# A change to a kernel

A Trainium2 kernel in Tile for eight cores. Each change is traced through the code before it is run; then its result is given, and at the end why.

## The inputs

From the reference program:

~~~python
D_MODEL = 1024
BATCH = 1
SEQ = 256
DEPTH = 2
N_BRANCH = 4
D_BRANCH = 256
S5_GROUP = 16
S5_GROUPS = D_BRANCH // S5_GROUP
S5_STATE = 64
HEAD_DIM = 64
FOX_HEADS = D_BRANCH // HEAD_DIM
SB_HEADS = D_BRANCH // HEAD_DIM
Q_BLOCK = 128
CONV_WIDTH = 31
D_FF = 2816
N_EXPERTS = 8
TOP_K = 2
D_FF_EXPERT = 2816
N_DENSE = (DEPTH + 1) // 2
N_MOE = DEPTH // 2
EPS = 1e-6
N_S5_IN = D_BRANCH
N_FOX_QKV = 3 * D_BRANCH
N_FOX_F = FOX_HEADS
N_CONV_IN = 2 * D_BRANCH
N_SB_QKV = 3 * D_BRANCH
N_GATES = N_BRANCH * D_MODEL
D_PROJ = N_S5_IN + N_FOX_QKV + N_FOX_F + N_CONV_IN + N_SB_QKV + N_GATES
SPLIT_POINTS = [N_S5_IN,
                N_S5_IN + N_FOX_QKV,
                N_S5_IN + N_FOX_QKV + N_FOX_F,
                N_S5_IN + N_FOX_QKV + N_FOX_F + N_CONV_IN,
                N_S5_IN + N_FOX_QKV + N_FOX_F + N_CONV_IN + N_SB_QKV]
kernel_name = "hybrid_s5_fox_conformer_stickbreak_moe"
~~~

The reference program's inputs, by name, type and shape, before any split over the cores:

~~~text
x: bfloat16 [1, 256, 1024]
g_mix: bfloat16 [2, 1024]
w_in: bfloat16 [2, 1024, 6404]
b_forget: bfloat16 [2, 4]
fox_q_gain: bfloat16 [2, 64]
fox_k_gain: bfloat16 [2, 64]
sb_q_gain: bfloat16 [2, 64]
sb_k_gain: bfloat16 [2, 64]
s5_lam_re: bfloat16 [2, 16, 64]
s5_lam_im: bfloat16 [2, 16, 64]
s5_log_dt: bfloat16 [2, 16]
s5_b_re: bfloat16 [2, 16, 64, 16]
s5_b_im: bfloat16 [2, 16, 64, 16]
s5_c_re: bfloat16 [2, 16, 16, 64]
s5_c_im: bfloat16 [2, 16, 16, 64]
s5_d: bfloat16 [2, 256]
s5_w_glu: bfloat16 [2, 256, 256]
conv_w: bfloat16 [2, 31, 256]
conv_b: bfloat16 [2, 256]
conv_ln_g: bfloat16 [2, 256]
conv_ln_b: bfloat16 [2, 256]
w_branch: bfloat16 [2, 4, 256, 1024]
w_out: bfloat16 [2, 1024, 1024]
g_ffn: bfloat16 [2, 1024]
ffn_w1: bfloat16 [1, 1024, 2816]
ffn_w3: bfloat16 [1, 1024, 2816]
ffn_w2: bfloat16 [1, 2816, 1024]
router_w: bfloat16 [1, 1024, 8]
router_b: bfloat16 [1, 8]
moe_w1: bfloat16 [1, 8, 1024, 2816]
moe_w3: bfloat16 [1, 8, 1024, 2816]
moe_w2: bfloat16 [1, 8, 2816, 1024]
~~~

## The kernel

This version passes the check below. Parts that the changes do not touch are left out, as marked.

~~~python
import math
import numpy as np
from concourse import mybir
import concourse.bass as bass
F32 = mybir.dt.float32
F16 = mybir.dt.float16
BF = mybir.dt.bfloat16
AF = mybir.ActivationFunctionType
OP = mybir.AluOpType
AX = mybir.AxisListType
C8 = ("core_a", "core_b", "hbm")
RG = [list(range(8))]
EPS = 1e-6
NEG = -1e30
MAGIC = 12582912.0
TWO_PI = 6.283185307179586
GELU_C = 0.7978845608028654
def input_shard_spec():
    return {
        "w_branch": (None, None, None, C8),
        "w_out": (None, None, C8),
        "ffn_w1": (None, None, C8),
# ... lines 23 to 40 left out
    def __init__(self, ap):
        self.ap = ap
    def __getitem__(self, i):
        return self.ap[i]
def kernel(tc, ins, outs):
    nc = tc.nc
    ins = {k: v[:] for k, v in ins.items()}
    V, S, P, T = nc.vector, nc.scalar, nc.gpsimd, nc.tensor
# ... lines 49 to 51 left out
    CAP = 96
    import contextlib
    with contextlib.ExitStack() as st:
# ... lines 55 to 58 left out
        psum = st.enter_context(tc.psum_pool(name="psum", bufs=7))
        psw = st.enter_context(tc.psum_pool(name="psw", bufs=1))
        def ps(shape, dt=F32):
            full = psum.tile([128, 2048 // mybir.dt.size(dt)], dt, name="ps", tag="ps")
            n = 1
            for s in shape[1:]:
                n *= s
            ap = full[0:shape[0], 0:n]
            if len(shape) == 3:
                ap = ap.rearrange("p (a b) -> p a b", a=shape[1])
            if len(shape) == 4:
                ap = ap.rearrange("p (a b c) -> p a b c", a=shape[1], b=shape[2])
            return ap
        TAGS = {"f1": ([128, 256], F32, 6), "f2": ([128, 2, 256], F32, 2), "h1": ([128, 256], F16, 5), "h2": ([128, 2, 256], F16, 8)}
        def tr(shape, dt=F32, tag=None, bufs=None):
            n = 1
            for x in shape[1:]:
                n *= x
            if n in (256, 512) and tag not in ("mse", "RB") and dt in (F32, F16, BF):
                key = ("f" if dt == F32 else "h") + str(n // 256)
                full = tmp.tile([128, n], dt, name=key, tag=key, bufs=TAGS[key][2])
                ap = full[0:shape[0], :]
                if len(shape) == 3:
                    ap = ap.rearrange("p (a b) -> p a b", a=shape[1])
                return AP_(ap)
            return tmp.tile(shape, dt, name=tag or "tr", tag=tag or ("tr%s_%s" % ("x".join(map(str, shape[1:])), mybir.dt.size(dt))), **({"bufs": bufs} if bufs else {}))
        wsrc = const.tile([128, 512], F16, name="wsrc")
        nc.vector.memset(wsrc[:], 0.0)
        wdst = psw.tile([128, 512], F32, name="wdst")
        def warm(n):
            for _ in range(n):
                T.matmul(wdst[:], wsrc[:, 0:128], wsrc[:], start=True, stop=True)
        class Bulk:
            ahead = 2.2
            def __init__(self):
                self.hist, self.queue = [], []
            def cost(self, ap):
                n = 2
                for x in ap.shape:
                    n *= x
                return max(n / 336e3 * (1 if ap.shape[-1] >= 256 else 2), 0.02)
            def dma_start(self, **kw):
                d = nc.sync.dma_start(**kw)
                t = 0.0
                for e, c in reversed(self.hist):
                    t += c
                    if t > self.ahead:
                        self.after(d, e)
                        break
                self.hist.append((d, self.cost(kw["out"])))
                return d
            def after(self, d, e):
                tc.add_manual_dep(d.ins, e.ins.name, mybir.DependencyInfo(mybir.DependencyClass.Sync, mybir.DependencyReason.DATA), reason="pace")
            def pump(self, n, gate=None):
                for kw in self.queue[:n]:
                    d = self.dma_start(**kw)
                    if gate is not None:
                        self.after(d, gate)
                        gate = None
                del self.queue[:n]
        class Later:
            def dma_start(self, **kw):
                bulk.queue.append(kw)
# ... lines 122 to 124 left out
        xtok = act.tile([128, 2, 1024], BF, name="xtok", tag="xk")
# ... lines 126 to 128 left out
        ones = const.tile([128, 128], F32, name="ones")
        V.memset(ones[:], 1.0)
        ident = const.tile([128, 128], F32, name="ident")
        P.affine_select(out=ident[:], in_=ones[:], pattern=[[-1, 128]], compare_op=OP.is_equal, fill=0.0, base=0, channel_multiplier=1)
        identb = const.tile([128, 128], BF, name="identb")
        V.tensor_copy(identb[:], ident[:])
        rowsA = const.tile([16, 128], BF, name="rowsA")
        S.dma_start(out=rowsA[:], in_=ins["g_mix"].rearrange("l (k p) -> (l k) p", p=128))
        rowsB = const.tile([16, 128], BF, name="rowsB")
        V.memset(rowsB[:], 0.0)
        cvn = const.tile([32, 2, 32], BF, name="cvn")
        V.memset(cvn[:], 0.0)
        bfg = const.tile([128, 2], BF, name="bfg")
# ... lines 142 to 146 left out
        pc = const.tile([128, 16], F32, name="pc")
        rowsL = const.tile([4, 128], BF, name="rowsL")
        ldt = const.tile([128, 2], BF, name="ldt")
        P.dma_start(out=rowsL[0:2, :], in_=ins["s5_lam_re"].rearrange("l g p -> l (g p)"))
        P.dma_start(out=rowsL[2:4, :], in_=ins["s5_lam_im"].rearrange("l g p -> l (g p)"))
# ... lines 152 to 154 left out
        bnat = const.tile([128, 2, 2, 16], BF, name="bnat")
        cnat = const.tile([32, 2, 2, 2, 64], BF, name="cnat")
        for a, nm in ((0, "s5_b_re"), (1, "s5_b_im")):
            P.dma_start(out=bnat[:, a, :, :], in_=ins[nm].rearrange("l j p h -> (j p) l h"))
        tvec = const.tile([128, 256], F32, name="tvec")
# ... lines 160 to 164 left out
        P.dma_start(out=rowsB[8:10, 0:32], in_=ins["s5_d"])
        P.dma_start(out=rowsB[10:12, 0:32], in_=ins["conv_b"])
# ... lines 167 to 170 left out
        P.dma_start(out=bfg[96:97, :], in_=ins["b_forget"].rearrange("l h -> h l"), allow_slow_non_contiguous=True)
        P.dma_start(out=pc[:], in_=tab[bass.ds(pid, 1), :].to_broadcast([128, 16]))
        NMO = 12
# ... lines 174 to 177 left out
        def load_up(f, tiles=None, eng=later):
            for i, (lst, src) in enumerate(((mw1, w1src), (mw3, w3src))):
                if tiles is None:
                    t = wts.tile([128, 8, 256], BF, name="mo", tag="mo", bufs=NMO)[:]
                else:
                    t = tiles[i]
                for hk in range(2):
                    eng.dma_start(out=t[:, 4 * hk:4 * hk + 4, :], in_=src[:, 4 * hk:4 * hk + 4, 256 * f:256 * f + 256])
                lst.append(t)
        class Mixed:
            def __init__(self, eng):
                self.eng, self.n, self.big = eng, 0, []
            def dma_start(self, **kw):
                self.eng.dma_start(**kw)
                self.n += 1
                if self.n % 2 == 0 and self.big:
                    self.eng.dma_start(**self.big.pop(0))
            def rest(self):
                for kw in self.big:
                    self.eng.dma_start(**kw)
        class Take:
            def __init__(self, lst):
                self.lst = lst
            def dma_start(self, **kw):
                self.lst.append(kw)
        def load_mix(l, eng):
            w = wts.tile([128, 8, 1024], BF, name="wp%d" % l, tag="A")
            src = ins["w_in"][l].rearrange("(k p) c -> p k c", p=128)
            def ld(dst, base, width):
                return eng.dma_start(out=w[:, :, dst:dst + width], in_=src[:, :, bass.ds(base, width)])
# ... lines 208 to 221 left out
        def load_mix2(l, eng):
            wg = wts.tile([128, 2, 256], BF, name="wg%d" % l, tag="wg")
            wb = wts.tile([128, 4, 128], BF, name="wb%d" % l, tag="wb")
# ... lines 225 to 229 left out
            wa = wts.tile([128, 4, 128], BF, name="wa%d" % l, tag="wa")
            for a, n in ((0, 1), (1, 3)):
                eng.dma_start(out=wa[64 * a:64 * a + 64, :, :], in_=ins["w_branch"][l, n].rearrange("(h p) c -> p h c", p=64))
            wo = wts.tile([128, 8, 128], BF, name="wo%d" % l, tag="wo")
            for hk in (slice(0, 4), slice(4, 8)):
                eng.dma_start(out=wo[:, hk, :], in_=ins["w_out"][l].rearrange("(k p) c -> p k c", p=128)[:, hk])
            wgp = wts.tile([128, 2, 2, 128], BF, name="wgp%d" % l, tag="wgp")
            return (wg, wgp), wb, wa, wo
        xown = act.tile([128, 2, 128], BF, name="xown")
# ... lines 239 to 244 left out
        rowsC = const.tile([24, 128], BF, name="rowsC")
# ... lines 246 to 249 left out
        fw = wts.tile([128, 8704], BF, name="fw", tag="B")
# ... lines 251 to 260 left out
        rwb = const.tile([128, 8, 9], BF, name="rwb")
# ... lines 262 to 264 left out
        rbb = const.tile([128, 9], BF, name="rbb")
# ... lines 266 to 268 left out
        GA = const.tile([128, 16], F32, name="GA")
        V.tensor_copy(GA[:], gp)
        xs = act.tile([128, 256], F32, name="xs0", tag="xs", bufs=2)
        XH = act.tile([128, 8, 256], F16, name="xh0", tag="xtA")
        XL = act.tile([128, 8, 256], F16, name="xl0", tag="mgaA")
        ssq = const.tile([128, 2], F32, name="ssq")
        junk = act.tile([128, 1024], BF, name="junk", tag="x2b")
        mhalf = const.tile([128, 2], F32, name="mhalf")
        V.memset(mhalf[:], -0.5)
        GL = const.tile([128, 4], F32, name="GL")
# ... lines 279 to 287 left out
        def xhs():
            for k in range(8):
                V.tensor_scalar(XH[:, k, :], pts[k // 4][:, k % 4, :], GA[:, k:k + 1], None, OP.mult)
        def xls(ks):
            for k in ks:
                V.scalar_tensor_tensor(XL[:, k, :], pts[k // 4][:, k % 4, :], GA[:, k:k + 1], XH[:, k, :], OP.mult, OP.subtract)
        rs0 = const.tile([128, 2], F32, name="rs0")
        V.tensor_copy(GL[:], gpb0)
        lre, lim = GL[:, 0:2], GL[:, 2:4]
        dt = const.tile([128, 2], F32, name="dt")
        S.activation(dt[:], ldt[:], AF.Exp)
        mag = const.tile([128, 2], F32, name="mag")
        ph = const.tile([128, 2], F32, name="ph")
        t0 = const.tile([128, 12, 2], F32, name="t0")
# ... lines 302 to 306 left out
        phn = const.tile([128, 2], F32, name="phn")
# ... lines 308 to 310 left out
        CT = const.tile([128, 2, 256], F16, name="CT")
        ST = const.tile([128, 2, 2, 256], F16, name="ST")
        CS1 = const.tile([128, 2, 2], F32, name="CS1")
        SC = 6.283185
        pms = [ps([128, 256]), ps([128, 256])]
        RB0 = tr([128, 256], F16, tag="RB")
        mone = const.tile([128, 1], F32, name="mone")
        V.memset(mone[:], -1.0)
        def kcoef(l, V=V):
            L = slice(l, l + 1)
# ... lines 321 to 327 left out
            if V is P:
                P.tensor_tensor(t0[:, 4, L], t0[:, 3, L], mone[:], OP.pow)
            else:
                V.reciprocal(t0[:, 4, L], t0[:, 3, L])
# ... lines 332 to 336 left out
            V.tensor_tensor(t0[:, 6, L], t0[:, 1, L], lim[:, L], OP.mult)
            V.tensor_tensor(t0[:, 5, L], t0[:, 5, L], t0[:, 6, L], OP.subtract)
            V.tensor_tensor(t0[:, 8, L], t0[:, 5, L], t0[:, 4, L], OP.mult)
        hpi = const.tile([128, 1], F32, name="hpi")
        V.memset(hpi[:], 1.5707963)
        ys_ = []
        ca = const.tile([128, 2], F32, name="ca")
        def angle(l):
            y = tr([128, 256], tag="angy")
            V.tensor_scalar(y[:], tvec[:], ph[:, l:l + 1], None, OP.mult)
            n1 = tr([128, 256], tag="angn")
            V.tensor_scalar(n1[:], y[:], MAGIC, None, OP.add)
            V.scalar_tensor_tensor(y[:], n1[:], MAGIC, y[:], OP.subtract, OP.subtract)
            ys_.append(y)
        def small_trig(l):
            y = ys_[l]
            S.activation(CS1[:, 1, l:l + 1], y[:, 1:2], AF.Sin, scale=-SC)
            S.activation(ca[:, l:l + 1], y[:, 1:2], AF.Abs)
            S.activation(CS1[:, 0, l:l + 1], ca[:, l:l + 1], AF.Sin, scale=-SC, bias=hpi[:])
        def big_trig(l):
            y = ys_[l]
            S.activation(ST[:, l, 0, :], y[:], AF.Sin, scale=-SC)
            S.activation(ST[:, l, 1, :], y[:], AF.Sin, scale=SC)
            S.activation(y[:], y[:], AF.Abs)
            S.activation(CT[:, l, :], y[:], AF.Sin, scale=-SC, bias=hpi[:])
# ... lines 362 to 364 left out
        big_trig(0)
        V.tensor_scalar(ssq[:], ssq[:], 1.0 / 1024, EPS, OP.mult, OP.add)
        P.tensor_tensor(rs0[:], ssq[:], mhalf[:], OP.pow)
        angle(1)
        small_trig(1)
        big_trig(1)
        kcoef(0)
        bm = const.tile([128, 32], F32, name="bm")
# ... lines 373 to 376 left out
        onesb = const.tile([128, 128], BF, name="onesb")
        P.memset(onesb[:], 1.0)
        identh = const.tile([128, 128], F16, name="identh")
        P.tensor_copy(identh[:], ident[:])
        blk = const.tile([128, 128], F32, name="blk")
# ... lines 382 to 384 left out
        epsc = const.tile([128, 4], F32, name="epsc")
        P.memset(epsc[:, 0:1], EPS)
        P.memset(epsc[:, 1:2], 1.0)
        rel = const.tile([128, 256], F32, name="rel")
        P.iota(rel[:], pattern=[[1, 256]], base=0, channel_multiplier=-1, allow_small_or_imprecise_dtypes=True)
        i4 = const.tile([128, 32], F32, name="i4")
        for g in range(4):
            P.tensor_copy(i4[32 * g:32 * g + 32, :], ident[0:32, 0:32])
        BB, CC, CW, DD = [], [], [], []
        def s5_consts(l):
            s5_a(l)
            s5_b(l)
        SB = {}
        def s5_a(l, then=None):
            kim = t0[:, 8, l:l + 1]
            bb = const.tile([128, 2, 32], F32, name="bbn%d" % l)
# ... lines 401 to 404 left out
            for j in range(2):
                sl = slice(64 * j, 64 * j + 64)
                V.scalar_tensor_tensor(bb[sl, 0, 16 * j:16 * j + 16], bnat[sl, 0, l, :], t0[sl, 7, l:l + 1], u1[sl, 0, :], OP.mult, OP.subtract)
                V.scalar_tensor_tensor(bb[sl, 1, 16 * j:16 * j + 16], bnat[sl, 1, l, :], t0[sl, 7, l:l + 1], u1[sl, 1, :], OP.mult, OP.add)
            bt = const.tile([32, 2, 128], F16, name="bt%d" % l)
# ... lines 410 to 422 left out
        def s5_b(l):
            pcx, pw = SB[l]
            ct = const.tile([128, 2, 32], F16, name="ct%d" % l)
# ... lines 426 to 428 left out
            dd = const.tile([32, 32], F16, name="dd%d" % l)
            P.tensor_scalar(dd[:], ident[0:32, 0:32], GB[0:32, 8 + l:9 + l], 0.0, OP.mult, OP.add)
            DD.append(dd)
            wc = const.tile([128, 8], F32, name="wc%d" % l)
# ... lines 433 to 437 left out
            cw = const.tile([128, 8, 32], F16, name="cw%d" % l)
            P.tensor_tensor(cw[:], i4[:].unsqueeze(1).to_broadcast([128, 8, 32]), wc[:].unsqueeze(2).to_broadcast([128, 8, 32]), OP.mult)
            CW.append(cw)
        onesln = const.tile([128, 1], F16, name="onesln")
        P.memset(onesln[:], 1.0 / 256)
        oneslnb = const.tile([128, 1], BF, name="oneslnb")
        P.memset(oneslnb[:], 1.0 / 256)
        mfox = const.tile([128, 256], BF, name="mfox")
        msb = const.tile([128, 256], BF, name="msb")
        bfn = const.tile([128, 2], F32, name="bfn")
        V.memset(bfn[64:96, :], 0.0)
        V.tensor_copy(bfn[96:97, :], bfg[96:97, :])
        GB = const.tile([128, 16], F32, name="GB")
        GC = const.tile([128, 24], F32, name="GC")
        rw = const.tile([128, 8, 18], F16, name="rw")
        tri = const.tile([128, 128], F16, name="tri")
        iot = const.tile([128, CAP], F16, name="iot")
        def late_consts():
            kcoef(1, P)
            P.affine_select(out=tri[:], in_=ones[:], pattern=[[1, 128]], compare_op=OP.is_gt, fill=0.0, base=0, channel_multiplier=-1)
            P.iota(iot[:], pattern=[[1, CAP]], base=0, channel_multiplier=0, allow_small_or_imprecise_dtypes=True)
        def late_consts2():
            s5_consts(1)
        def rw_consts():
# ... lines 462 to 470 left out
            V.tensor_tensor(sel[:], rwb[:], gb, OP.mult)
            V.tensor_tensor(rw[:, :, 9:18], sel[:], rw[:, :, 0:9], OP.subtract)
            diag = act.tile([128, 8, 128], F16, name="diag", tag="xn")
            for k in range(8):
# ... lines 475 to 477 left out
        def scale_ffn():
            for k in range(8):
                V.tensor_scalar(fr1[:, k, :], fw1[:, k, :], GC[:, k:k + 1], None, OP.mult)
            for k in range(7):
                V.tensor_scalar(fr3[:, k, :], fw3[:, k, :], GC[:, k:k + 1], None, OP.mult)
        def scale_ffn2():
            for k in range(7, 8):
                V.tensor_scalar(fr3[:, k, :], fw3[:, k, :], GC[:, k:k + 1], None, OP.mult)
        def buf(shape, name, tag, dt=F16):
            return act.tile(shape, dt, name=name, tag=tag)
        G1 = [buf([128, 4, 256], "g1_%d" % l, "g1_%d" % l) for l in range(2)]
        YAG = [buf([128, 8, 128], "yag%d" % l, "yag%d" % l) for l in range(2)]
# ... lines 490 to 492 left out
        sem_i = [0]
        def bcast(cc, out_ap, in_ap, pattern, sem=None, a2a=False):
            if sem is None:
                sem = cc.sems[sem_i[0]]
                sem_i[0] += 1
            return sem, cc.remote_dma_broadcast_einops(out_ap, in_ap, remote_sem=sem, **({"rearrange": pattern} if a2a else {"repeat": pattern}))
        def allgather(cc, o, i, pattern="R p f -> S p R f", a2a=False):
            sem, n = bcast(cc, o, i, pattern, a2a=a2a)
            cc.wait_inc(sem, n, acquire=[o])
        def root(pq, scale, half=F32):
            ln = tr([128, 256], tag="lnt")
            S.activation(ln[:], pq, AF.Ln, scale=scale, bias=epsc[:, 0:1])
            mse = tr([128, 256], tag="mse")
            V.tensor_scalar(mse[:], pq, scale, EPS, OP.mult, OP.add)
            RB = tr([128, 256], half, tag="RB")
            S.activation(RB[:], ln[:], AF.Exp, scale=-0.5)
            return mse, RB
        def root0():
            for i, q in ((0, rs0), (1, ssq)):
                for j in range(2):
                    T.matmul(pms[i][:, 128 * j:128 * j + 128], q[:, j:j + 1].to_broadcast([128, 128]), ident[:], start=True, stop=True)
            V.tensor_copy(RB0[:], pms[0])
            o_ = tr([128, 256], tag="mse")
            S.copy(o_[:], pms[1])
            return o_, RB0
        def early_consts():
            gpb = ps([128, 16], BF)
            T.transpose(gpb, rowsB[:], identb[0:16, 0:16])
            V.tensor_copy(GB[:], gpb)
            V.tensor_scalar(GB[:, 4:6], GB[:, 4:6], 0.125, None, OP.mult)
        def mid_consts():
            gpc = ps([128, 24], BF)
            T.transpose(gpc, rowsC[:], identb[0:24, 0:24])
            V.tensor_copy(GC[:], gpc)
            po = ps([128, 256], BF)
            for j in range(2):
                T.transpose(po[:, 128 * j:128 * j + 128], xown[:, j, :], identb[:])
            V.tensor_copy(xs[:], po)
        def sumsq(XT, then=None):
            x2 = act.tile([128, 8, 256], BF, name="x2", tag="x2b")
            V.tensor_tensor(x2[:, 0:5, :], XT[:, 0:5, :], XT[:, 0:5, :], OP.mult)
            S.activation(x2[:, 5:8, :], XT[:, 5:8, :], AF.Square)
            if then:
                then()
            pq = ps([128, 256])
            for k in range(8):
                T.matmul(pq, onesb[:], x2[:, k, :], start=(k == 0), stop=(k == 7))
            return pq
        def scale_mix(l, W):
            Wf = W[:].bitcast(F16)
            WH = wts.tile([128, 8, 256], F16, name="wh%d" % l, tag="wh")
            WL = wts.tile([128, 8, 256], F16, name="wl%d" % l, tag="wl")
            for k in range(8):
                g = GA[:, 8 * l + k:8 * l + k + 1]
                S.activation(WH[:, k, :], W[:, k, 0:256], AF.Copy, scale=g)
                V.tensor_scalar(Wf[:, k, 384:481], W[:, k, 384:481], g, None, OP.mult)
            def low(ks):
                for k in ks:
                    g = GA[:, 8 * l + k:8 * l + k + 1]
                    V.scalar_tensor_tensor(WL[:, k, :], W[:, k, 0:256], g, WH[:, k, :], OP.mult, OP.subtract)
            return Wf, WH, WL, low
        def mixer(cc, l, xs, X, Wn, Wv, qkt, pqs, M2, ex, fills, hook):
            wg, wb, wa, wo = M2
            fr = slice(96, 97)
            qk = [ps([128, 256]) for _ in range(2)]
            def proj_qk(a, i):
                Wq, Xq = qkt[i]
                for k in range(8):
                    T.matmul(qk[a], Wq[:, k, 128 * a:128 * a + 128], Xq[:, k, :], start=(i == 0 and k == 0), stop=(i == 1 and k == 7))
            pd = ps([97, 256])
            for k in range(8):
                T.matmul(pd, Wn[:, k, 384:481], X[:, k, :], start=(k == 0), stop=(k == 7))
            mse, RB = pqs()
            XN = act.tile([128, 8, 256], F16, name="xn%d" % l, tag="xn")
            if l:
                for k in range(8):
                    P.tensor_scalar(XN[:, k, :], X[:, k, :], GA[:, 8 * l + k:8 * l + k + 1], 0.0, OP.mult, OP.add)
            proj_qk(0, 0)
            proj_qk(1, 0)
# ... lines 572 to 581 left out
            P.memset(us[:, 0:32], 0.0)
            ff = tr([128, 3, 256], tag="ff", bufs=1)
            P.tensor_scalar(ff[fr, 0, :], pn[fr, :], bfn[fr, l:l + 1], -1.0, OP.add, OP.mult)
            XS = XN if l else X
            def xn(hs):
                for h in hs:
                    P.tensor_tensor(XN[:, 2 * h:2 * h + 2, :], XS[:, 2 * h:2 * h + 2, :], RB[:].unsqueeze(1).to_broadcast([128, 2, 256]), OP.mult)
            xn(range(4))
            pbu = ps([128, 2, 256])
            pbs = ps([128, 2, 256])
            for a in range(2):
                T.matmul(pbu[:, a, :], BB[l][:, a, :], u16[:], start=True, stop=True)
            for a in range(2):
                T.matmul(pbs[:, a, :], BB[l][:, 1 - a, :], u16[:], start=True, stop=True)
            tb = tr([64, 256], tag="tb")
            V.tensor_scalar(tb[32:64, :], pn[64:96, :], -40.0, None, OP.max)
            S.activation(tb[32:64, :], tb[32:64, :], AF.Exp, scale=-1.0)
            S.activation(tb[32:64, :], tb[32:64, :], AF.Ln, bias=epsc[32:64, 1:2])
# ... lines 600 to 618 left out
            for a in range(2):
                pbk[a] = ps([128, 256])
                T.matmul(pbk[a], blk[:], nrm[a][:], start=True, stop=True)
            def norm(a):
                s1 = tr([128, 256], tag="s1")
                V.scalar_tensor_tensor(s1[:], mse[:], EPS, pbk[a], OP.mult, OP.add)
                S.activation(s1[:], s1[:], AF.Ln)
                S.activation(s1[:], s1[:], AF.Exp, scale=-0.5)
                nrm[a] = s1
# ... lines 628 to 631 left out
            def scan(a):
                V.tensor_tensor_scan(w[:, a, :], mag[:, l:l + 1].to_broadcast([128, 256]), m1[:, a, :], 0.0, OP.mult, OP.add)
# ... lines 634 to 644 left out
            e1 = act.tile([32, 2, 256], F16, name="e1_%d" % l, tag="e1", bufs=1)
# ... lines 646 to 660 left out
            V.tensor_tensor(pp[:], w[:], cosb, OP.mult)
            S.activation(ff[fr, 1, :], ff[fr, 0, :], AF.Abs)
            S.activation(ff[fr, 1, :], ff[fr, 1, :], AF.Exp, scale=-1.0)
            S.activation(ff[fr, 1, :], ff[fr, 1, :], AF.Ln, bias=epsc[fr, 1:2])
            QQ = tr([128, 128], tag="QQ")
            V.scalar_tensor_tensor(QQ[:], qk[0][:, bass.ds(vpid, 128)], GB[:, 4 + l:5 + l], nrm[0][:, bass.ds(vpid, 128)], OP.mult, OP.mult)
            KK = tr([128, 256], tag="KK")
            V.scalar_tensor_tensor(KK[:], qk[1], GB[:, 6 + l:7 + l], nrm[1][:], OP.mult, OP.mult)
            V.scalar_tensor_tensor(ff[fr, 0, :], ff[fr, 0, :], 0.0, ff[fr, 1, :], OP.max, OP.add)
            y5 = ps([32, 256])
            T.matmul(y5, DD[l][:], u16[:], start=True, stop=False)
            warm(3)
            T.matmul(y5, CC[l][:, 0, :], pq[:, 1, :], start=False, stop=False)
            T.matmul(y5, CC[l][:, 1, :], pq[:, 0, :], start=False, stop=False)
            T.matmul(y5, CC[l][:, 0, :], pp[:, 0, :], start=False, stop=False)
            T.matmul(y5, CC[l][:, 1, :], pp[:, 1, :], start=False, stop=True)
            y2 = tr([32, 256], tag="y2")
            S.activation(y2[:], y5, AF.Square)
            pz = ps([128, 256])
            T.matmul(pz, identb[:], msb[:], start=True, stop=False)
            pf = ps([128, 256])
            T.matmul(pf, identb[:], mfox[:], start=True, stop=False)
            T.matmul(pz, QQ[64:128, :], KK[64:128, :], start=False, stop=True)
            T.matmul(pf, QQ[0:64, :], KK[0:64, :], start=False, stop=False)
            tz = tr([128, 256], tag="tz")
            V.tensor_scalar(tz[:], pz, 40.0, None, OP.min)
            V.tensor_tensor_scan(ff[fr, 2, :], ff[fr, 0, :], ff[fr, 0, :], 0.0, OP.add, OP.bypass)
            V.scalar_tensor_tensor(y2[:], y2[:], 1.0 / 0.044715, y5, OP.add, OP.mult)
            V.tensor_scalar(y2[:], y2[:], -40.0 / (2.0 * GELU_C * 0.044715), None, OP.max)
            vt = act.tile([128, 2, 128], F16, name="vt%d" % l, tag="vt")
            pv = ps([128, 2, 128])
            for j in range(2):
                for k in range(8):
                    T.matmul(pv[:, j, :], XN[:, k, 128 * j:128 * j + 128], Wv[:, k, 256:384], start=(k == 0), stop=(k == 7))
            T.matmul(pf, ones[fr, :], ff[fr, 2, :], start=False, stop=True, tile_position=(96, 0))
            cc.wait_inc(sem6, n6, acquire=[g1[:, 2:4, :]])
            cu = g1[:, 2:4, :]
            c2 = tr([128, 2, 256], BF, tag="c2")
            S.activation(c2[:], cu, AF.Square)
            pst = ps([128, 2, 2])
            for i, src, on in ((0, cu, onesln), (1, c2, oneslnb)):
                for h in range(2):
                    for k in range(2):
                        T.matmul(pst[:, i, h:h + 1], src[:, k, 128 * h:128 * h + 128], on[:], start=(k == 0), stop=(k == 1))
            S.activation(tz[:], tz[:], AF.Exp)
            S.activation(tz[:], tz[:], AF.Ln, bias=epsc[:, 1:2])
            S.activation(tz[:], tz[:], AF.Exp, scale=-1.0)
            nm = tr([128, 1], tag="nm")
            V.tensor_reduce(nm[:], pf, AX.X, OP.max, negate=True)
            pr = tr([128, 256], F16, tag="pr")
            sm = tr([128, 1], tag="sm")
            S.activation(pr[:], pf, AF.Exp, bias=nm[:], accum_out=sm[:])
            S.copy(vt[:], pv)
            tg = act.tile([128, 4, 256], F16, name="tg%d" % l, tag="tg")
            pgs = [None, None]
            def gate(n):
                if n % 2 == 0:
                    pgs[n // 2] = ps([128, 2, 256])
                for k in range(8):
                    T.matmul(pgs[n // 2][:, n % 2, :], Wv[:, k, 512 + 128 * n:640 + 128 * n], XN[:, k, :], start=(k == 0), stop=(k == 7))
            gate(0)
            S.activation(y2[:], y2[:], AF.Exp, scale=-2.0 * GELU_C * 0.044715)
            S.activation(y2[:], y2[:], AF.Ln, bias=epsc[0:32, 1:2])
            S.activation(y2[:], y2[:], AF.Exp, scale=-1.0)
            sta = tr([128, 4, 2], tag="sta")
            stb = tr([128, 2, 2], F16, tag="stb")
            V.tensor_copy(sta[:, 0:2, :], pst)
            V.tensor_tensor(sta[:, 2, :], sta[:, 0, :], sta[:, 0, :], OP.mult)
            V.tensor_tensor(sta[:, 1, :], sta[:, 1, :], sta[:, 2, :], OP.subtract)
            V.tensor_scalar(sta[:, 1, :], sta[:, 1, :], 0.0, EPS, OP.max, OP.add)
            P.tensor_tensor(sta[:, 2, :], sta[:, 1, :], mhalf[:], OP.pow)
            R = tr([128, 257], tag="R", bufs=1)
            P.memset(R[:, 256:257], 1.0)
            V.tensor_tensor_scan(R[:, 255::-1], tz[:, ::-1], tz[:, ::-1], 1.0, OP.mult, OP.bypass)
            V.reciprocal(sm[:], sm[:])
            pr2 = tr([128, 256], F16, tag="pr2")
            V.tensor_scalar(pr2[:], pr[:], sm[:], None, OP.mult)
            V.tensor_copy(stb[:, 0, :], sta[:, 2, :])
            V.scalar_tensor_tensor(stb[:, 1, :], sta[:, 0, :], -1.0, sta[:, 2, :], OP.mult, OP.mult)
            az = tr([128, 256], F16, tag="az")
            V.tensor_tensor(az[:], R[:, 1:257], R[:, 0:256], OP.subtract)
            pab = ps([128, 2, 256])
            for i in range(2):
                for h in range(2):
                    T.matmul(pab[:, i, 128 * h:128 * h + 128], stb[:, i, h:h + 1].to_broadcast([128, 128]), identh[:], start=True, stop=True)
            pabh = tr([128, 2, 256], F16, tag="pabh")
            S.copy(pabh[:], pab)
# ... lines 748 to 750 left out
            for a, src in ((0, pr2), (1, az)):
# ... lines 752 to 755 left out
                V.tensor_copy(sT[:], pT)
                sTs.append(sT)
                if a == 0:
                    d = V.tensor_tensor(e1[:, 0, :], y5, y2[:], OP.mult)
                    hook("s5", d)
                    sem5 = None
                    n5 = 0
                    for j in range(2):
                        sem5, n = bcast(cc, g1[:, j, :], e1[16 * j:16 * j + 16, 0, :], "R p f -> S (R p) f", sem=sem5)
                        n5 += n
            for a in range(2):
                for j in range(2):
                    T.matmul(py[64 * a:64 * a + 64, :], vt[:, j, 64 * a:64 * a + 64], sTs[a][:, j, :], start=(j == 0), stop=(j == 1))
            gate(1)
            cz = tr([128, 2, 256], F16, tag="cz")
            V.tensor_tensor(cz[:], cu, pabh[:, 0, :].unsqueeze(1).to_broadcast([128, 2, 256]), OP.mult)
            ya = act.tile([128, 128], F16, name="ya%d" % l, tag="ya", bufs=1)
# ... lines 773 to 788 left out
            for j in range(2):
                for k in range(2):
                    T.matmul(pgl[:, j, :], wg[:, k, j, :], g1[:, k, :], start=(k == 0), stop=(k == 1))
            gate(2)
            gate(3)
            hook("gates", None)
            tgl = tr([128, 2, 256], F16, tag="tgl")
# ... lines 796 to 801 left out
            pd4 = act.tile([128, 4, 256], F16, name="pd4_%d" % l, tag="pd4")
# ... lines 803 to 817 left out
            mg = act.tile([128, 256], F16, name="mg%d" % l, tag="mg", bufs=1)
# ... lines 819 to 829 left out
        def exch_x(cc, px, sc, xs, nm, XT, fill, hook):
            x2 = act.tile([128, 256], F32, name="xs" + nm, tag="xs", bufs=2)
            xh = act.tile([128, 256], F16, name="xh" + nm, tag="xh", bufs=1)
# ... lines 833 to 849 left out
        def hook0(at, d):
            if at == "s5":
                bulk.pump(2, d)
            if at == "gates":
                L1["W"] = load_mix(1, later)
                bulk.pump(4)
            if at == "mg":
                bulk.pump(3, d)
            if at == "x":
                bulk.pump(7, d)
# ... lines 860 to 866 left out
        def fill_f():
            L1['s'] = scale_mix(1, W1)
        XT1 = XTm0
        hid = act.tile([128, 3, 256], F16, name="hid")
        FN = (128, 128, 96)
        sent = []
        def ffn_mm(j, a, ks=(0, 8)):
            n = FN[j]
            for k in range(*ks):
                T.matmul(pab_[j][0:n, a, :], (fr1, fr3)[a][:, k, 128 * j:128 * j + n], XT1[:, k, :], start=(k == 0), stop=(k == 7))
        pab_ = [ps([128, 2, 256]) for _ in range(3)]
        ffn_mm(0, 0, (0, 5))
        x2 = act.tile([128, 8, 256], BF, name="x2", tag="x2b")
# ... lines 880 to 886 left out
        rt1 = tr([128, 2], tag="rtok3")
        V.tensor_scalar(rt1[:], pss1, 1.0 / 1024, EPS, OP.mult, OP.add)
        rh1 = tr([128, 2], F16, tag="rh1")
        P.tensor_tensor(rh1[:], rt1[:], mhalf[:], OP.pow)
        ffn_mm(0, 1)
        prb = ps([128, 256])
        for j in range(2):
            T.matmul(prb[:, 128 * j:128 * j + 128], rh1[:, j:j + 1].to_broadcast([128, 128]), identh[:], start=True, stop=True)
        RB = tr([128, 256], F16, tag="RB")
        V.tensor_copy(RB[:], prb)
# ... lines 897 to 902 left out
        def hid_a(j):
            n = FN[j]
            abs_[j] = ab = tr([128, 2, 256], F16, tag="ab")
            tas[j] = ta = tr([128, 256], F16, tag="ta")
            V.tensor_tensor(ab[0:n, 0, :], pab_[j][0:n, 0, :], RB[0:n, :], OP.mult)
            S.activation(ta[0:n], ab[0:n, 0, :], AF.Tanh, scale=0.5)
        def hid_b(j):
            n = FN[j]
            V.tensor_tensor(abs_[j][0:n, 1, :], pab_[j][0:n, 1, :], RB[0:n, :], OP.mult)
        def hid_c(j):
            n = FN[j]
            ab, ta = abs_[j], tas[j]
            V.scalar_tensor_tensor(ta[0:n], ta[0:n], 1.0, ab[0:n, 0, :], OP.add, OP.mult)
            d = V.tensor_tensor(hid[0:n, j, :], ta[0:n], ab[0:n, 1, :], OP.mult)
            sent.append(bcast(cc, hga[0:n, j], hid[0:n, j, :], "R p f -> S p R f"))
            return d
# ... lines 919 to 940 left out
        wB = wts.tile([128, 8704], BF, name="wB", tag="B")
        for f in range(2):
            load_up(6 + f, [wB[:, 4096 * f + 2048 * i:4096 * f + 2048 * i + 2048].rearrange("p (k c) -> p k c", k=8) for i in range(2)])
        hmx = act.tile([128, 3 * 8 * 256], F16, name="hmx", tag="hga")
        hm = hmx[:, 0:22 * CAP].rearrange("p (f c) -> p f c", f=22)
        def load_w2(n):
            for i in range(n):
                c, f = len(mw2) // 6, 4 * (len(mw2) % 6)
                if len(mw2) == 0:
                    t = act.tile([128, 4, 512], BF, name="w2a", tag="xtA")[:]
                elif len(mw2) == 1:
                    t = act.tile([128, 4, 512], BF, name="w2b", tag="mgaA")[:]
                elif len(mw2) == 2:
                    t = hmx[:, 4096:6144].bitcast(BF).rearrange("p (f c) -> p f c", f=4)
                else:
                    t = wts.tile([128, 4, 512], BF, name="mo", tag="mo", bufs=NMO)[:]
                for hk in range(0, min(4, 22 - f), 2):
                    later.dma_start(out=t[:, hk:hk + 2, :], in_=w2src[:, f + hk:f + hk + 2, 512 * c:512 * c + 512])
                mw2.append(t)
        def hook1(at, d):
# ... lines 961 to 966 left out
            if at == "gates":
                wA = wts.tile([128, 8192], BF, name="wA", tag="A")
                for f in range(2):
                    load_up(8 + f, [wA[:, 4096 * f + 2048 * i:4096 * f + 2048 * i + 2048].rearrange("p (k c) -> p k c", k=8) for i in range(2)])
                load_up(10, [wts.tile([128, 8, 256], BF, name="up10%d" % i, tag=t)[:] for i, t in enumerate(("wh", "wl"))])
# ... lines 972 to 988 left out
        x2 = act.tile([128, 8, 256], BF, name="x2", tag="x2b")
# ... lines 990 to 994 left out
        rtok = tr([128, 2], tag="rtok3")
        V.tensor_scalar(rtok[:], pss, 1.0 / 1024, EPS, OP.mult, OP.add)
        S.activation(rtok[:], rtok[:], AF.Ln)
        S.activation(rtok[:], rtok[:], AF.Exp, scale=-0.5)
        diag = L1["diag"]
        pts3 = []
        for i in range(4):
            pt = ps([128, 4, 128])
            for k in range(4):
                kk = 4 * (i % 2) + k
                T.matmul(pt[:, k, :], XT3[:, kk, 128 * (i // 2):128 * (i // 2) + 128], diag[:, kk, :], start=True, stop=True)
            pts3.append(pt.rearrange("p k c -> p (k c)"))
        xk3 = act.tile([128, 2, 1024], F16, name="xk3", tag="xk")
# ... lines 1008 to 1014 left out
        for j in range(2):
            V.max(m8[:, j, :], lg[:, j, 0:8])
        l1 = tr([128, 6, 2], tag="l1")
        mask = act.tile([128, 2], F16, name="mask")
        V.tensor_tensor(mask[:], lg[:, :, 8], m8[:, :, 1], OP.is_ge)
        rm = act.tile([128, 2], F32, name="rm")
# ... lines 1021 to 1023 left out
        ppos = ps([128, 2])
        T.matmul(ppos, tri[:], mask[:], start=True, stop=False)
        T.matmul(ppos[:, 1:2], onesb[:], mask[:, 0:1], start=False, stop=True)
        pcnt = ps([128, 1])
        for j in range(2):
            T.matmul(pcnt, onesb[:], mask[:, j:j + 1], start=(j == 0), stop=(j == 1))
        cnt = act.tile([1, 1], mybir.dt.int32, name="cnt")
        pos = act.tile([128, 2], F32, name="pos")
        V.tensor_copy(pos[:], ppos)
        Sr = act.tile([128, 2, CAP], F16, name="Sr")
        for j in range(2):
            V.tensor_scalar(Sr[:, j, :], iot[:], pos[:, j:j + 1], rm[:, j:j + 1], OP.is_equal, OP.mult)
        hg = act.tile([128, 8, CAP], F16, name="hg")
        def gather():
            for kk in range(2):
                pg = ps([128, 4, CAP])
                for k in range(4):
                    for j in range(2):
                        T.matmul(pg[:, k, :], xk3[:, j, 128 * (4 * kk + k):128 * (4 * kk + k) + 128], Sr[:, j, :], start=(j == 0), stop=(j == 1))
                (S.copy if kk else V.tensor_copy)(hg[:, 4 * kk:4 * kk + 4, :], pg)
        gather()
        V.tensor_copy(cnt[:], pcnt[0:1, :])
        V.tensor_tensor(l1[:, 1, :], lg[:, :, 8], m8[:, :, 0], OP.subtract)
        V.tensor_tensor(l1[:, 4, :], m8[:, :, 1], m8[:, :, 0], OP.subtract)
        S.preload_act_table_set("exp_and_others")
        S.activation(l1[:, 1, :], l1[:, 1, :], AF.Exp)
# ... lines 1050 to 1053 left out
        wcomb = act.tile([128, 2], F32, name="wcomb")
        V.scalar_tensor_tensor(wcomb[:], l1[:, 1, :], 0.5, mask[:], OP.mult, OP.mult)
        Sw = act.tile([128, 2, CAP], F16, name="Sw")
        SwT = act.tile([CAP, 2, 128], F16, name="SwT")
        def up(f, ws):
            pab = ps([128, 2, 2, CAP])
            for a, wsrc in enumerate(ws):
                for i in range(2):
                    for k in range(8):
                        T.matmul(pab[:, a, i, :], wsrc[:, k, 128 * i:128 * i + 128], hg[:, k, :], start=(k == 0), stop=(k == 7))
            ta = tr([128, 2, CAP], F16, tag="tam")
            S.activation(ta[:], pab[:, 0], AF.Tanh, scale=0.5)
            V.scalar_tensor_tensor(ta[:], ta[:], 1.0, pab[:, 0], OP.add, OP.mult)
            V.tensor_tensor(hm[:, 2 * f:2 * f + 2, :], ta[:], pab[:, 1], OP.mult)
# ... lines 1068 to 1082 left out
        posp = act.tile([128, 2], F32, name="posp")
        V.tensor_copy(posp[:], pos[:])
        ysum = act.tile([CAP, 1024], F32, name="ysum", tag="xn")
        def more_tokens():
            V.tensor_scalar(posp[:], posp[:], float(CAP), None, OP.subtract)
            for j in range(2):
                V.tensor_scalar(Sr[:, j, :], iot[:], posp[:, j:j + 1], rm[:, j:j + 1], OP.is_equal, OP.mult)
# ... lines 1090 to 1096 left out
            with tc.For_i(0, 2816, 256, iteration_sync="staggered") as fo:
                ws = []
                for src in (w1src, w3src):
                    t = wts.tile([128, 8, 256], BF, name="mo", tag="mo", bufs=NMO)
                    nc.sync.dma_start(out=t[:], in_=src[:, :, bass.ds(fo, 256)])
                    ws.append(t)
                t = wts.tile([128, 2, 1024], BF, name="mo", tag="mo", bufs=NMO)
# ... lines 1104 to 1123 left out
            for c in range(2):
                for j in range(2):
                    po2 = ps([128, 512])
                    T.matmul(po2, SwT[:, j, :], yg[:, 512 * c:512 * c + 512], start=True, stop=True)
                    o = yo[:, j, 4 * c:4 * c + 4, :].rearrange("p a b -> p (a b)")
                    V.tensor_tensor(o, po2, o, OP.add)
        yg = act.tile([CAP, 1024], F16, name="yg")
        yo = act.tile([128, 2, 8, 128], F16, name="yo", tag="x2b")
        yT = act.tile([128, 8, CAP], F16, name="yT", tag="xn")
        def down(acc, c, d, f):
            T.matmul(acc, mw2[6 * c + f // 4][:, f % 4, 128 * d:128 * d + 128], hm[:, f, :], start=(f == 0), stop=(f == 21))
        def done(acc, c, d):
            (V.tensor_copy if d % 2 else S.copy)(yT[:, 4 * c + d, :], acc)
        def turn(pt, c, d):
            T.transpose(pt[:, d, :], yT[:, 4 * c + d, :], identh[:])
        def keep(pt, c, d0, d1, eng):
            eng(yg[:, 512 * c + 128 * d0:512 * c + 128 * d1], pt[:, d0:d1, :].rearrange("p a b -> p (a b)"))
        def spread(po, c, d0, d1):
            for j in range(2):
                T.matmul(po[j][:, 128 * d0:128 * d1], SwT[:, j, :], yg[:, 512 * c + 128 * d0:512 * c + 128 * d1], start=True, stop=True)
        def put(po, c, d0, d1):
            for j in range(2):
                (V.tensor_copy if j else S.copy)(yo[:, j, 4 * c + d0:4 * c + d1, :].rearrange("p a b -> p (a b)"), po[j][:, 128 * d0:128 * d1])
# ... lines 1147 to 1188 left out
        ob = act.tile([128, 2, 128], BF, name="ob")
# ... lines 1190 to 1201 left out
~~~

## The check

Each version is built for the chip and then run in the instruction-level simulator with its race detector on. The run must end, and the outputs must be finite and agree with the reference within bounds. A version can fail by a data race, a semaphore race, a deadlock, NaN or inf, wrong values, a read of memory that it has not written, or a refusal by the build. The simulator fills memory that was never written with NaN and refuses most reads of bytes that still belong to an earlier tile. Tile gives a tile its slot at its first write; tiles of one tag take their slots in the order in which the code first writes them, while other ready work may be reordered; a deadlock over slots is found when the kernel is built. The race detector takes semaphore waits and drains, with what follows from them, as order. Queue order serves between TensorE's matmuls and transposes, except in the row-tile case below; on another engine it does not order a compute instruction's write after an earlier compute instruction's read, whatever the distance. It also counts as data races, when nothing orders them, two engines on one PSUM bank and 32-partition quadrant, reads included; two matmuls from different row tiles of one tiling mode into one bank and quadrant; and two Pool instructions in which different Q7 cores both read or both write the same 16 partitions, the cores being counted from each operand's start partition. A wait on an engine's compute instruction covers its earlier compute instructions. Most reads of SBUF or PSUM bytes last written under another tensor's name are refused, padding included.

## Change 1, to the kernel above

~~~diff
--- before.py
+++ after.py
@@ -667,6 +667,7 @@
             KK = tr([128, 256], tag="KK")
             V.scalar_tensor_tensor(KK[:], qk[1], GB[:, 6 + l:7 + l], nrm[1][:], OP.mult, OP.mult)
             V.scalar_tensor_tensor(ff[fr, 0, :], ff[fr, 0, :], 0.0, ff[fr, 1, :], OP.max, OP.add)
+            V.tensor_tensor_scan(ff[fr, 2, :], ff[fr, 0, :], ff[fr, 0, :], 0.0, OP.add, OP.bypass)
             y5 = ps([32, 256])
             T.matmul(y5, DD[l][:], u16[:], start=True, stop=False)
             warm(3)
@@ -682,17 +683,6 @@
             T.matmul(pf, identb[:], mfox[:], start=True, stop=False)
             T.matmul(pz, QQ[64:128, :], KK[64:128, :], start=False, stop=True)
             T.matmul(pf, QQ[0:64, :], KK[0:64, :], start=False, stop=False)
-            tz = tr([128, 256], tag="tz")
-            V.tensor_scalar(tz[:], pz, 40.0, None, OP.min)
-            V.tensor_tensor_scan(ff[fr, 2, :], ff[fr, 0, :], ff[fr, 0, :], 0.0, OP.add, OP.bypass)
-            V.scalar_tensor_tensor(y2[:], y2[:], 1.0 / 0.044715, y5, OP.add, OP.mult)
-            V.tensor_scalar(y2[:], y2[:], -40.0 / (2.0 * GELU_C * 0.044715), None, OP.max)
-            vt = act.tile([128, 2, 128], F16, name="vt%d" % l, tag="vt")
-            pv = ps([128, 2, 128])
-            for j in range(2):
-                for k in range(8):
-                    T.matmul(pv[:, j, :], XN[:, k, 128 * j:128 * j + 128], Wv[:, k, 256:384], start=(k == 0), stop=(k == 7))
-            T.matmul(pf, ones[fr, :], ff[fr, 2, :], start=False, stop=True, tile_position=(96, 0))
             cc.wait_inc(sem6, n6, acquire=[g1[:, 2:4, :]])
             cu = g1[:, 2:4, :]
             c2 = tr([128, 2, 256], BF, tag="c2")
@@ -702,6 +692,15 @@
                 for h in range(2):
                     for k in range(2):
                         T.matmul(pst[:, i, h:h + 1], src[:, k, 128 * h:128 * h + 128], on[:], start=(k == 0), stop=(k == 1))
+            pv = ps([128, 2, 128])
+            def pvm(i):
+                j, k = i // 8, i % 8
+                T.matmul(pv[:, j, :], XN[:, k, 128 * j:128 * j + 128], Wv[:, k, 256:384], start=(k == 0), stop=(k == 7))
+            for i in range(4):
+                pvm(i)
+            T.matmul(pf, ones[fr, :], ff[fr, 2, :], start=False, stop=True, tile_position=(96, 0))
+            tz = tr([128, 256], tag="tz")
+            V.tensor_scalar(tz[:], pz, 40.0, None, OP.min)
             S.activation(tz[:], tz[:], AF.Exp)
             S.activation(tz[:], tz[:], AF.Ln, bias=epsc[:, 1:2])
             S.activation(tz[:], tz[:], AF.Exp, scale=-1.0)
@@ -710,25 +709,31 @@
             pr = tr([128, 256], F16, tag="pr")
             sm = tr([128, 1], tag="sm")
             S.activation(pr[:], pf, AF.Exp, bias=nm[:], accum_out=sm[:])
+            vt = act.tile([128, 2, 128], F16, name="vt%d" % l, tag="vt")
+            for i in range(4, 16):
+                pvm(i)
             S.copy(vt[:], pv)
+            sta = tr([128, 4, 2], tag="sta")
+            stb = tr([128, 2, 2], F16, tag="stb")
+            V.tensor_copy(sta[:, 0:2, :], pst)
+            V.scalar_tensor_tensor(y2[:], y2[:], 1.0 / 0.044715, y5, OP.add, OP.mult)
+            V.tensor_tensor(sta[:, 2, :], sta[:, 0, :], sta[:, 0, :], OP.mult)
+            V.tensor_scalar(y2[:], y2[:], -40.0 / (2.0 * GELU_C * 0.044715), None, OP.max)
+            V.tensor_tensor(sta[:, 1, :], sta[:, 1, :], sta[:, 2, :], OP.subtract)
+            V.tensor_scalar(sta[:, 1, :], sta[:, 1, :], 0.0, EPS, OP.max, OP.add)
+            P.tensor_tensor(sta[:, 2, :], sta[:, 1, :], mhalf[:], OP.pow)
             tg = act.tile([128, 4, 256], F16, name="tg%d" % l, tag="tg")
             pgs = [None, None]
-            def gate(n):
-                if n % 2 == 0:
+            def gate(n, ks=(0, 8)):
+                if n % 2 == 0 and ks[0] == 0:
                     pgs[n // 2] = ps([128, 2, 256])
-                for k in range(8):
+                for k in range(*ks):
                     T.matmul(pgs[n // 2][:, n % 2, :], Wv[:, k, 512 + 128 * n:640 + 128 * n], XN[:, k, :], start=(k == 0), stop=(k == 7))
             gate(0)
+            gate(1)
             S.activation(y2[:], y2[:], AF.Exp, scale=-2.0 * GELU_C * 0.044715)
             S.activation(y2[:], y2[:], AF.Ln, bias=epsc[0:32, 1:2])
             S.activation(y2[:], y2[:], AF.Exp, scale=-1.0)
-            sta = tr([128, 4, 2], tag="sta")
-            stb = tr([128, 2, 2], F16, tag="stb")
-            V.tensor_copy(sta[:, 0:2, :], pst)
-            V.tensor_tensor(sta[:, 2, :], sta[:, 0, :], sta[:, 0, :], OP.mult)
-            V.tensor_tensor(sta[:, 1, :], sta[:, 1, :], sta[:, 2, :], OP.subtract)
-            V.tensor_scalar(sta[:, 1, :], sta[:, 1, :], 0.0, EPS, OP.max, OP.add)
-            P.tensor_tensor(sta[:, 2, :], sta[:, 1, :], mhalf[:], OP.pow)
             R = tr([128, 257], tag="R", bufs=1)
             P.memset(R[:, 256:257], 1.0)
             V.tensor_tensor_scan(R[:, 255::-1], tz[:, ::-1], tz[:, ::-1], 1.0, OP.mult, OP.bypass)
@@ -756,6 +761,7 @@
                 V.tensor_copy(sT[:], pT)
                 sTs.append(sT)
                 if a == 0:
+                    gate(2, (0, 2))
                     d = V.tensor_tensor(e1[:, 0, :], y5, y2[:], OP.mult)
                     hook("s5", d)
                     sem5 = None
@@ -763,10 +769,11 @@
                     for j in range(2):
                         sem5, n = bcast(cc, g1[:, j, :], e1[16 * j:16 * j + 16, 0, :], "R p f -> S (R p) f", sem=sem5)
                         n5 += n
+            gate(2, (2, 5))
             for a in range(2):
                 for j in range(2):
                     T.matmul(py[64 * a:64 * a + 64, :], vt[:, j, 64 * a:64 * a + 64], sTs[a][:, j, :], start=(j == 0), stop=(j == 1))
-            gate(1)
+            gate(2, (5, 8))
             cz = tr([128, 2, 256], F16, tag="cz")
             V.tensor_tensor(cz[:], cu, pabh[:, 0, :].unsqueeze(1).to_broadcast([128, 2, 256]), OP.mult)
             ya = act.tile([128, 128], F16, name="ya%d" % l, tag="ya", bufs=1)
@@ -789,7 +796,6 @@
             for j in range(2):
                 for k in range(2):
                     T.matmul(pgl[:, j, :], wg[:, k, j, :], g1[:, k, :], start=(k == 0), stop=(k == 1))
-            gate(2)
             gate(3)
             hook("gates", None)
             tgl = tr([128, 2, 256], F16, tag="tgl")
~~~

### Trace

1. The hunks in the diff's order.
 - The scan into `ff[fr, 2, :]` moves up, to follow the `ff[fr, 0, :]` max/add on Vector.
 - The block of `tz`, the two `y2` Vector steps, `vt`, `pv` with its 16 matmuls, and the `ones[fr]` matmul leaves its old place.
 - After the `pst` matmuls come `pv`, `pvm(0..3)`, the `ones[fr]` matmul into `pf`, and the `tz` min.
 - After `pr` come `vt`, `pvm(4..15)`, the copy of `pv`, the `sta` chain with the `y2` steps woven in, and the Pool `pow`.
 - `gate` gains `ks`. `gate(1)` follows `gate(0)`. `gate(2)` is split (0,2), (2,5), (5,8) around the transposes and `py`, and its old call goes.
 - Tags touched: PSUM "ps" (7 slots), "f1" (`y2`, `tz`), "ff", "sta", "stb", "vt".

2. The scan. It reads `ff[fr, 0, :]`, last written by `V.scalar_tensor_tensor(ff[fr, 0, :], ..., OP.max, OP.add)`, now the line just above. Could it read stale values? The Trainium skill on VectorE warns that the drain does not make a same-engine read-after-write safe; here both operands are tracked tile accesses, and Tile emits the wait. `ff` has one buffer, and plane 2 is written before its reader, the `ones[fr]` matmul. Closed.

3. `pst` ahead of `pv`. TensorE now meets the `sem6`-dependent `pst` matmuls before the `pv` and `ones` matmuls. Can a core wait for an increment that a peer sends only later? `sem6, n6` are already bound when `cc.wait_inc(sem6, n6, ...)` is reached, so the send is traced before the wait, in unprinted lines, and neither that send nor `g1[:, 2:4, :]` can read `pv`, `pf` after `ones`, or `tz`, which are created later. No cycle follows from the move.

4. `pf` across the gap. The group is `identb` with start, `QQ[0:64]` without, then `ones[fr, :]` with stop at `tile_position=(96, 0)`. Between the second and third there are now 8 `pst` and 4 `pv` matmuls, formerly 16 `pv`. Does another `start` clear the bits of `pf`? By the PSUM page, `start` clears one 2 KiB bank on the written quadrants. `pst` and `pv` come from `ps()`, a full bank each, and `pf` is still live, so its bank is not theirs. Row tiles: `QQ[0:64]` is a 64-row tile at row 0 and `ones[fr]` a 32-row tile at row 96. These are different tiling modes, not two row tiles of one mode, and full-array matmuls stand between them. Closed by the check's own wording.

5. `pv` split over 16 trips. i=0: j=0, k=0, start. i=3: k=3. After the `pf` matmul, i=4: j=0, k=4, adding. i=7: k=7, stop. i=8: j=1, k=0, start: this clears the bank's bits, but the j=0 sums are complete and data are not cleared. i=15: j=1, k=7, stop. `S.copy(vt[:], pv)` follows all sixteen. `pvm` computes its own `j, k`, so an outer `j` does not leak in.

6. `tz` and softmax. `tz` min reads `pz`, complete after `QQ[64:128]`; it is written before its Exp. `nm` reduces `pf` on Vector, `pr` reads `pf` on ScalarE: one bank, two readers. `pr` takes `bias=nm[:]`, so it follows `nm`. The `ones` matmul is traced before both, so the true dependency remains.

7. `y2` and `sta`. `y2` is written by Square from `y5`, then Vector add/mult and max, then ScalarE Exp, Ln, Exp. In the new text both Vector steps still precede `S.activation(y2[:], y2[:], AF.Exp, ...)`. Is `y5` read by two engines at once? The Vector step reads `y2`, so it follows the Square. `sta[:, 0:2, :]` is copied from `pst` before the mult, the subtract, the clamp and the Pool `pow` into plane 2. The interleaved `y2` steps touch other bytes. `stb` still reads `sta[:, 2, :]` after the pow. The Pool pow uses SBUF operands only, and input and output both start at partition 0, so each core keeps its own partitions.

8. SBUF rings. `tr` maps `KK`, `y2`, `tz` to "f1" with 6 slots; first-write order stays KK, y2, tz with no other f1 request put between. "h1" order stays pr, pr2, az, with `sT` unmoved relative to these. "h2" keeps c2 before pabh and cz. `vt` still has one write and its readers come later. No deadlock arises over these tags.

9. PSUM slots. Requests by first write after the change: y5, pz, pf, pst, pv, pgs[0], pab, pT of a=0, pgs[1], pT of a=1, py, then later ones. The first seven can fill the pool. pT(0) needs a release: `pz` goes when `tz` min has read it, earlier in every queue. pgs[1] needs another: `pf` goes after `pr`. pT(1) can take that of `pst` (freed by the `sta` copy) and py that of `pv` (freed by `S.copy(vt[:], pv)`). `pab` goes after `pabh`. Live at the moment pgs[1] is taken: y5, pgs[0], pT(0), itself, at most pab and one unseen: six or fewer. Does any of those releases depend on a later matmul? None of tz, pr, sta, vt or pabh does. `y5` is freed by `e1`, which needs only `y2` and `y5`, not `gate(2)`.

10. pgs[1] now lives earlier, through partly unprinted lines (`773 to 788`). Formerly it was taken with `pgl` already in use, and the tiles of that point plus pgs[1] fitted in seven. In the new span the long-lived ones are pgs[0], pgs[1], py, pgl: four, leaving three. The unprinted requests cannot be counted; nothing printed exceeds seven.

11. Gate accumulation. `gate(0)`: allocation, k=0..7. `gate(1)`: same bank, columns of n=1; its start clears bits after n=0 is complete. `gate(2, (0, 2))`: `ks[0] == 0`, allocates pgs[1], k=0 start, k=1. `gate(2, (2, 5))`: k=2,3,4, no allocation since ks[0]=2. `gate(2, (5, 8))`: k=5,6,7, stop at 7. All eight k once. `gate(3)`: n odd, no allocation, writes `[:, 1, :]` of the same bank after n=2 ended. The matmuls between (pT, py) use other banks. Is `gate(2, (0, 2))` executed once? It is under `if a == 0:`, so yes.

12. `hook("s5", d)` and the two broadcasts of `e1[.., 0, :]` keep their order after `d`; semaphore and counts `sem5`, `n5` are unaltered. The added matmuls sit on TensorE only.

13. Weighing. The moves keep each value's writer before its reader, each PSUM group whole, and each ring in order. The riskiest new access is the early pgs[1], opened between the two transposes; it is closed by the earlier releases of pz, pf, pst and pv through `tz`, `pr`, `sta` and `vt`. The forecast is a pass, with residual doubt over slot use in the unprinted lines.

Verdict before the run: it passes the check (chance of passing: 88 in 100).

### Result

The version passed the check.

## Why change 1 passed

A near version read memory that it had not written, or went out of bounds:

~~~text
concourse.bass_interp.WorkerFailure: Worker process crashed during simulation: 1 (exit code 1), 2 (exit code 1), 3 (exit code 1), 4 (exit code 1), 5 (exit code 1), 6 (exit code 1), 7 (exit code 1), 8 (exit code 1)
Worker 1 raised RuntimeError: Attempt to read data for psum tensor ps_702 (id: 33) accessed memory that's potentially conflicting with
- ps_605 (line 62, id: 26)
(The other workers' errors are in this exception's `raised`, and on stderr.)
~~~

From that version to this one:

~~~diff
--- before.py
+++ after.py
@@ -726,5 +726,5 @@
             pgs = [None, None]
             def gate(n, ks=(0, 8)):
-                if n % 2 == 0:
+                if n % 2 == 0 and ks[0] == 0:
                     pgs[n // 2] = ps([128, 2, 256])
                 for k in range(*ks):
~~~

The place where this could most easily have broken is the split of `gate(2)` into `(0, 2)`, `(2, 5)` and `(5, 8)`. All three calls have n even. What keeps the eight k terms in one PSUM tile is `if n % 2 == 0 and ks[0] == 0:`. Only the first call binds `pgs[1]`; the k=2 to 4 and k=5 to 7 matmuls, with `start` false, add to the tile that k=0 opened, and `gate(3)` fills its other half.

The near version has `if n % 2 == 0:`. There each of the three calls takes a fresh `ps([128, 2, 256])`. The second tile receives only k=2 to 4 and the last only k=5 to 7 in the n=2 half, without `start`, so by the PSUM page these matmuls add where earlier written-bits are set. Its message, a read through `ps_702` that conflicts with `ps_605`, fits this: an accumulating matmul met bytes still under an older tile's name. Which of these two tiles is `ps_702` stays open, since the message names no instruction.

The other moves hold because writers stay ahead of readers: all sixteen `pvm` trips precede `S.copy(vt[:], pv)`, and the `ones[fr, :]` matmul closes `pf` before `nm` and `pr` read it.

On a chip. No chip run of this version is shown, and a pass in the simulator leaves that open.

The trace in hindsight. The forecast was right. Step 11 decided it: it ran the three `gate(2)` calls and noted that `ks[0]` = 2 allocates nothing; the same test covers 5. Step 13 instead called the early `pgs[1]` slot the riskiest access; the near version's message points at the allocation guard.

Step 9 rested on left-out lines in "Requests by first write after the change: y5, pz, pf, pst, pv, pgs[0], pab, pT of a=0, pgs[1], pT of a=1". `gate(2, (0, 2))` is in the body of the `a` loop after `V.tensor_copy(sT[:], pT)`, and the order among the printed requests stands, but lines of that loop are left out, so where `pT` is requested rests on a guess.

Step 10 rested on left-out lines; the pass settles that the slots fit. Step 3 rested on the unprinted send.

To carry over. When one accumulation is split over several calls of a helper that also takes the PSUM tile, run each call's arguments through the allocation test and check that only the call holding the `start` matmul takes a tile.
